# A change to a kernel

A Trainium2 kernel in Tile. Each change is traced through the code before it is run; then its result is given, and at the end why.

## The inputs

From the reference program:

~~~python
D_MODEL = 1024
BATCH = 1
SEQ = 256
DEPTH = 2
CHUNK = 64
Q_BLOCK = 128
NORM_EPS = 1e-6
NEG_INF = -1e30
N_EVEN = (DEPTH + 1) // 2
N_ODD = DEPTH // 2
RWKV_HEAD_DIM = 64
RWKV_WIDTH = D_MODEL // 2
RWKV_HEADS = RWKV_WIDTH // RWKV_HEAD_DIM
DECAY_LORA = 64
ICLR_LORA = 64
GATE_LORA = 160
RWKV_GN_EPS = 1e-5 * RWKV_HEAD_DIM
RWKV_SPLITS = (RWKV_WIDTH, 2 * RWKV_WIDTH, 3 * RWKV_WIDTH,
               3 * RWKV_WIDTH + DECAY_LORA, 3 * RWKV_WIDTH + DECAY_LORA + ICLR_LORA)
RWKV_COLS = 3 * RWKV_WIDTH + DECAY_LORA + ICLR_LORA + GATE_LORA
S5_WIDTH = D_MODEL - RWKV_WIDTH
S5_GROUP = 16
S5_GROUPS = S5_WIDTH // S5_GROUP
S5_STATE = 64
S5_DT_MIN = 1e-3
S5_DT_MAX = 1e-1
IN_COLS = RWKV_COLS + S5_WIDTH
MIX_WIDTH = RWKV_WIDTH + S5_WIDTH
DIFF_HEAD_DIM = 64
DIFF_V_DIM = 2 * DIFF_HEAD_DIM
DIFF_HEADS = D_MODEL // DIFF_V_DIM
DIFF_WIDTH = DIFF_HEADS * DIFF_V_DIM
MEM_LEN = 256
MEM_HEADS = 4
MEM_HEAD_DIM = D_MODEL // MEM_HEADS
D_FF = 2816
N_EXPERTS = 8
TOP_K = 2
def setup_inputs(seed=0):
    out = dict(first_inputs(seed))
    for name, value in second_inputs(seed + 1).items():
        if name != "x":
            out[name + "_2"] = value
    return out
def setup_inputs(seed=0):
    import zlib
    import numpy as np
    out = dict(_drawn_inputs(seed))
    spreads = {}
    factors = {'norm_xattn': 4.273,
     'norm_mem': 4.042,
     'xa_q_gain': 4.222,
     'xa_k_gain': 3.902,
     'rw_k_k': 8.0,
     's5_lam_re': 64.0,
     's5_b_glu': 2.932,
     'da_lam_q1': 4.105,
     'norm1_g_2': 5.443,
     'q_norm_g_2': 48.912,
     'k_norm_g_2': 44.296,
     'sg_norm_g_2': 64.0,
     'norm2_g_2': 21.605,
     'moe_b_router': 4.763,
     'sg_b_2': 8.0}
    for name, (base, spread) in spreads.items():
        noise = np.random.default_rng([zlib.crc32(name.encode()), seed]).standard_normal(out[name].shape)
        drawn = base * np.exp(spread * noise) if base else spread * noise
        out[name] = jnp.asarray(drawn.astype(out[name].dtype))
    for name, factor in factors.items():
        out[name] = (out[name] * factor).astype(out[name].dtype)
    return out
~~~

## The kernel

This version passes the check below. Parts that the changes do not touch are left out, as marked.

~~~python
import math
from contextlib import ExitStack
import numpy as np
import concourse.bass as bass
import concourse.tile as tile
from concourse import mybir
from concourse.masks import make_identity
F32 = mybir.dt.float32
F32R = mybir.dt.float32r
I32 = mybir.dt.int32
U32 = mybir.dt.uint32
AF = mybir.ActivationFunctionType
ALU = mybir.AluOpType
AX = mybir.AxisListType.X
PSUM = bass.MemoryType.PSUM
EPS = 1e-6
NEG = -1e30
PHASES = ["mix0", "xa0", "ff0", "mix1", "xa1", "ff1", "b0", "bf0", "b1", "bf1"]
JB = 2
LX = 2
LD = 3
LB = 3
LM = 3
SD = 2
RQ = 9
RQ2 = 4
SC = 0
# ... lines 28 to 33 stand in the diff
NE = 6
NP = 2
NR = 1
NM = 1
ZN = 2
EI = 2
SE = 2
SG = 1
WBUF = (6, 6, 1024)
BUFS = {"mix0": (3, 2, 1024)}
ZB = ["WA", "G0", "k0", "r0", "v0", "k1", "r1", "v1", "u0", "u1", "u2", "u3", "k2", "r2", "v2", "k3", "r3", "v3", "G1", "Z"]
def s_tiles(blocks):
    a = np.stack(blocks).reshape(len(blocks) // 2, 2, 8, 128, 128)
    return np.ascontiguousarray(a.transpose(0, 3, 1, 2, 4)).reshape(-1, 128, 2048)
def m_tiles(w):
    n = w.shape[1] // 512
    k = w.shape[0] // 512
    a = w.reshape(k, 4, 128, n, 512).transpose(3, 0, 2, 1, 4)
    return np.ascontiguousarray(a).reshape(n * k, 128, 2048)
def d_tiles(w):
    a = w.reshape(-1, 2, 128, 1024).transpose(0, 2, 1, 3)
    return np.ascontiguousarray(a).reshape(-1, 128, 2048)
def col_blocks(w):
    return [w[:, i:i + 128] for i in range(0, w.shape[1], 128)]
def tok(a):
    return np.ascontiguousarray(a.reshape(2, 128, -1).transpose(1, 0, 2))
def layout(I, phases):
    A = {}
    cols, off = [], {}
    def col(name, v):
        v = np.asarray(v, np.float32).reshape(-1, 128).T
        off[name] = (sum(c.shape[1] for c in cols), v.shape[1])
        cols.append(v)
    def dup(v):
        return np.concatenate([v, v])
    A["x"] = tok(I["x"][0])
    A["mem"] = tok(I["mem"][0])
    for l in range(2):
        for n in ("norm_mix", "norm_xattn", "norm_mem", "norm_ffn"):
            col(n + str(l), I[n][l])
        for n in ("xa_q_gain", "xa_k_gain"):
            col(n + str(l), I[n][l])
    for l in range(2):
        A["w_kv%d" % l] = m_tiles(I["xa_w_kv"][l])
        A["w_q%d" % l] = m_tiles(I["xa_w_q"][l])
# ... lines 79 to 174 left out
def build(tc, dram, off, out, phases):
    nc = tc.nc
    ctx = ExitStack()
    cp = ctx.enter_context(tc.tile_pool(name="cp", bufs=1))
# ... lines 179 to 181 left out
    pp = ctx.enter_context(tc.tile_pool(name="pp", bufs=1, space=PSUM))
# ... lines 183 to 208 left out
    np_ = ctx.enter_context(tc.tile_pool(name="np", bufs=1, side="right", reuse_waits="tile"))
# ... lines 210 to 236 left out
    def drive(*gens, bg=iter(()), slow=iter(()), every=1):
        nonlocal rounds
        gens = list(gens)
        while gens:
            for g in list(gens):
                try:
                    next(g)
                except StopIteration:
                    gens.remove(g)
            rounds += 1
            if rounds % every == 0:
                next(slow, None)
            if pace is None:
                next(bg, None)
            else:
                with tc.issue_after(pace.ins):
                    next(bg, None)
    def every(g, n):
        while True:
            for _ in range(n):
                next(g, None)
# ... lines 258 to 264 left out
    def idle(n):
        for _ in range(n):
            yield
    def chain(*fns):
        for f in fns:
            yield from f
    def mm3(ps, ah, al, bh, bl, st, sp):
        T.matmul(ps, ah, bh, start=st, stop=False)
        T.matmul(ps, ah, bl, start=False, stop=False)
        T.matmul(ps, al, bh, start=False, stop=sp)
# ... lines 275 to 311 left out
    def norm_new(gain, tag="C", xp=None):
        p = xp or np_
# ... lines 314 to 327 left out
        ps = psA((128, 4, 128), tag)
# ... lines 329 to 351 left out
    def norm_end(nm):
        hi, lo, ss, gain, tag = nm[:5]
        n = 1024 // (junk_at or (ap, 512))[1]
        while n > 1:
# ... lines 356 to 363 left out
    def norm_T(x, gain, tag="C", xp=None):
# ... lines 365 to 368 left out
        nm = norm_new(gain, tag, xp)
# ... lines 370 to 376 left out
        ps = psC((128, 2, 128))
# ... lines 378 to 383 left out
    def proj_M(xh, xl, name, c, tag=None):
        ps = [psA(tag=tag) for _ in range(2)]
        for j in range(2):
            w = wt(name, 2 * c + j)
            for kk in range(4):
                k = 4 * j + kk
                for t in range(2):
                    ts = slice(t * 128, t * 128 + 128)
                    mm3(ps[t], xh[:, k, ts], xl[:, k, ts], *w(kk * 512, 512), k == 0, k == 7)
                yield
        return ps
    def run(g):
        while True:
            try:
                next(g)
            except StopIteration as e:
                return e.value
    def down_acc(y, xh, xl, name, i, first, last):
        w = wt(name, i)
        for kk in range(2):
            k = 2 * i + kk
            for n in range(2):
                for t in range(2):
                    ts = slice(t * 128, t * 128 + 128)
                    mm3(y[t][n], xh(k)[:, ts], xl(k)[:, ts], *w(kk * 1024 + n * 512, 512),
                        k == 2 * first, k == 2 * last + 1)
    def down_last(y, xh, xl, name, tiles):
        nonlocal ready
        w = [wt(name, j) for j in tiles]
        nm = norm_new(nxt) if nxt else None
        tr = []
        for g, (n, t) in enumerate(((0, 0), (0, 1), (1, 0), (1, 1))):
            s = slice(n * 512, n * 512 + 512)
            ts = slice(t * 128, t * 128 + 128)
            with tc.issue_after(tr[g - 2].ins) if nm and g >= 2 else ExitStack():
                for j, wj in zip(tiles, w):
                    for kk in range(2):
                        k = 2 * j + kk
                        mm3(y[t][n], xh(k)[:, ts], xl(k)[:, ts], *wj(kk * 1024 + n * 512, 512), False, k == 2 * tiles[-1] + 1)
            V.tensor_tensor(h[:, t, s], y[t][n], h[:, t, s], op=ALU.add)
            if nm:
                tr.append(norm_part(nm, ht, n, t))
            else:
                nc.sync.dma_start(out[t * 128:t * 128 + 128, s], h[:, t, s])
        if nm:
            ready = norm_end(nm)
    def out_proj(xh, xl, name, last=2, order=(0, 1, 2, 3)):
        y = [[psA(tag=g) for _ in range(2)] for g in "AD"]
# ... lines 432 to 439 stand in the diff
            m = [m2[:, t] for t in range(2)]
        for t in range(2):
            nc.sync.dma_start(m[t], dram("mem")[:, t])
        xh, xl, rm = norm_T(m, "norm_mem%d" % l, tag, xp)
# ... lines 444 to 452 stand in the diff
                for a in range(2):
                    s = slice(a * 256, a * 256 + 256)
                    V.tensor_scalar(kn[t][:, s], kn[t][:, s], ks[t][:, a:a + 1], None, op0=ALU.mult)
                pt = psC((128, 4, 128))
                for b in range(4):
                    T.transpose(pt[:, b], kn[t][:, b * 128:(b + 1) * 128], ident)
                for b in range(2):
# ... lines 460 to 466 stand in the diff
                for kk in range(4):
                    k = 4 * j + kk
                    for t in range(2):
                        ts = slice(t * 128, t * 128 + 128)
                        wh, wl = w(kk * 512, 512)
                        mm3(ps[t], xh[:, k, ts], xl[:, k, ts], wh, wl, k == 0, k == 7)
                    yield
                if pend:
                    heads_T(*pend)
                    pend = None
            if c >= 2:
                for t in range(2):
                    S.activation(v[:, t, (c - 2) * 512:(c - 1) * 512], ps[t], AF.Copy, scale=rm[t])
                continue
            kn = [st.tile([128, 512], F32, tag="kn", name="kn", bufs=2) for _ in range(2)]
            for t in range(2):
                S.copy(kn[t], ps[t])
# ... lines 484 to 493 stand in the diff
            if st is None:
                j = ap.tile([128, 512], F32, tag="junk", name="hj", bufs=JB)
            else:
                j = st.tile([128, 256], F32, tag="junk", name="hj", bufs=JB if st is ap else 1)
            if nh <= 2:
                for a in range(nh):
                    jj = j if st is not None else j[:, a * d:(a + 1) * d]
                    x = src[t][:, a * d:(a + 1) * d]
                    S.activation(jj, x, AF.Square, accum_out=ss[:, t, a:a + 1])
            else:
                S.activation(j[:, :nh * d], src[t][:, :nh * d], AF.Square)
# ... lines 505 to 517 stand in the diff
            rq = head_norm([q[:, t] for t in range(2)], rm, 2, 256)
            qT = ap.tile([128, 4, 256], F32, tag="qT", name="qT", bufs=2)
            for b2 in range(2):
                pt = psC((128, 2, 2, 128))
                for a in range(2):
                    for t in range(2):
                        b = 2 * b2 + a
                        T.transpose(pt[:, a, t], q[:, t, b * 128:(b + 1) * 128], ident)
                S.copy(qT[:, 2 * b2:2 * b2 + 2].rearrange("p a t -> p (a t)"), pt.rearrange("p a t c -> p (a t c)"))
            yield
            pT = ap.tile([128, 2, 2, 256], F32, tag="pT", name="pT", bufs=2)
            for t in range(2):
                sc = psB((128, 2, 256))
                for a in range(2):
                    for d in range(2):
                        T.matmul(sc[:, a], qT[:, 2 * a + d, t * 128:(t + 1) * 128], kT[:, 4 * c + 2 * a + d],
                                 start=d == 0, stop=d == 1)
                nm = ap.tile([128, 2], F32, tag="nm", name="nm", bufs=2)
                V.tensor_reduce(nm, sc, axis=AX, op=ALU.max, negate=True)
                nb = ap.tile([128, 2], F32, tag="nb", name="nb", bufs=2)
                V.tensor_tensor(nb, nm, rq[t], op=ALU.mult)
                p = ap.tile([128, 2, 256], F32, tag="p", name="p", bufs=2)
                sm = ap.tile([128, 2], F32, tag="sm", name="sm", bufs=2)
                for a in range(2):
                    S.activation(p[:, a], sc[:, a], AF.Exp, bias=nb[:, a:a + 1], scale=rq[t][:, a:a + 1],
                                 accum_out=sm[:, a:a + 1])
                rc = ap.tile([128, 2], F32, tag="rc", name="rc", bufs=2)
                V.reciprocal(rc, sm)
                for a in range(2):
                    V.tensor_scalar(p[:, a], p[:, a], rc[:, a:a + 1], None, op0=ALU.mult)
                yield
                pt = psC((128, 2, 2, 128))
                for a in range(2):
                    for m in range(2):
                        T.transpose(pt[:, a, m], p[:, a, m * 128:(m + 1) * 128], ident)
                V.tensor_copy(pT[:, :, :, t * 128:(t + 1) * 128], pt)
                yield
            for b2 in range(2):
                po = psA((128, 2, 256), XP[c]) if XP[c] else psB((128, 2, 256))
                for a in range(2):
                    b = 2 * b2 + a
                    for m in range(2):
                        T.matmul(po[:, a], v[:, m, c * 512 + b * 128:c * 512 + (b + 1) * 128], pT[:, b // 2, m],
                                 start=m == 0, stop=m == 1)
                s = slice(4 * c + 2 * b2, 4 * c + 2 * b2 + 2)
# ... lines 563 to 569 stand in the diff
        xh, xl, rm = norm_T(ht, "norm_mix1")
        dist = ap.tile([128, 384], F32, name="dist")
        S.dma_start(dist, dram("dist"))
        dr = ap.tile([128, 384], F32R, name="dr")
        G.tensor_scalar(dr, dist, 1.0, None, op0=ALU.mult)
        si = ap.tile([128, 8, 128], F32R, name="si")
        for i in range(8):
            G.tensor_scalar(si[:, i], ident, 2.0 ** -(i + 1), None, op0=ALU.mult)
        ones = ap.tile([128, 128], F32, name="ones")
        G.memset(ones, 1.0)
        lp = ap.tile([128, 2], F32, name="lp")
        V.tensor_tensor(lp[:, 0:1], col("lam_q1"), col("lam_k1"), op=ALU.mult)
        V.tensor_tensor(lp[:, 1:2], col("lam_q2"), col("lam_k2"), op=ALU.mult)
        pl = psC()
        T.matmul(pl[:, :2], ones, lp, start=True, stop=True)
        le = ap.tile([128, 2], F32, name="le")
        S.activation(le, pl[:, :2], AF.Exp)
        nlam = ap.tile([128, 1], F32, name="nlam")
        V.tensor_tensor(nlam, le[:, 1:2], le[:, 0:1], op=ALU.subtract)
        V.tensor_scalar(nlam, nlam, -linit, None, op0=ALU.add)
        gk = ap.tile([128, 1], F32, name="dgk")
        V.scalar_tensor_tensor(gk, col("da_q_gain"), 0.125, col("da_k_gain"), op0=ALU.mult, op1=ALU.mult)
        gs = ap.tile([128, 1], F32, name="dgs")
        V.tensor_scalar(gs, col("da_sub_gain"), 1.0 - linit, None, op0=ALU.mult)
        oh = ap.tile([128, 8, 256], F32R, name="oTh")
        ol = ap.tile([128, 8, 256], F32R, name="oTl")
        def qk(c, scale):
            ps = yield from proj_M(xh, xl, "w_qkv", c, tags[0])
            qn = ap.tile([128, 2, 512], F32, tag="qn", name="qn", bufs=2)
            for t in range(2):
                S.copy(qn[:, t], ps[t])
            rq = head_norm([qn[:, t] for t in range(2)], rm, 8, 64)
            for t in range(2):
                q3 = qn[:, t].rearrange("p (a b) -> p a b", a=8)
                V.tensor_tensor(q3, q3, rq[t][:, :, None].to_broadcast([128, 8, 64]), op=ALU.mult)
            yield
            qT = ap.tile([128, 4, 256], F32, tag="dqT" if scale is None else "dkT", name="dqT", bufs=2)
            for b2 in range(2):
                pt = psC((128, 2, 2, 128))
                for a in range(2):
                    for t in range(2):
                        b = 2 * b2 + a
# ... lines 612 to 619 left out
        def qkv(c):
            qT = yield from qk(c, None)
            kT = yield from qk(2 + c, gk)
            ps = yield from proj_M(xh, xl, "w_qkv", 4 + c, tags[0])
# ... lines 624 to 626 left out
            qkvs[c] = (qT, kT, v)
        def attn(c):
            qT, kT, v = qkvs[c]
            po = [psA((128, 4, 128), "A") for _ in range(2)]
            for i2 in range(2):
                pts = [psC((128, 3, 128)) for _ in range(2)]
                for t in range(2):
                    n = 128 * (t + 1)
                    sc = [psB((128, 2, 256)) for _ in range(2)]
                    for x in range(2):
# ... lines 637 to 639 left out
                        for a in range(2):
                            g = slice(64 * a, 64 * a + 64)
                            pm = T.matmul(sc[a][:, x, :n], qT[g, i, t * 128:t * 128 + 128], kT[g, i, :n],
# ... lines 643 to 658 left out
                    yield pm
                    for x in range(2):
                        for m in range(t + 1):
                            pm = T.transpose(pts[x][:, t + m], p[:, 0, x, m * 128:(m + 1) * 128], ident)
                    yield pm
                for x in range(2):
                    i = 2 * i2 + x
                    at = ap.tile([128, 3, 128], F32, tag="at", name="at", bufs=2)
                    S.copy(at, pts[x])
                    hs = slice(i * 128, i * 128 + 128)
                    T.matmul(po[0][:, i], at[:, 0], v[:, 0, hs], start=True, stop=True)
                    T.matmul(po[1][:, i], at[:, 1], v[:, 0, hs], start=True, stop=False)
                    pm = T.matmul(po[1][:, i], at[:, 2], v[:, 1, hs], start=False, stop=True)
                yield pm
            ss = ap.tile([128, 2, 4], F32, tag="oss", name="oss", bufs=2)
            ons = []
            for t in range(2):
                on = ap.tile([128, 4, 128], F32, tag="qn", name="on", bufs=2)
                S.copy(on, po[t])
                j = ap.tile([128, 512], F32, tag="junk", name="hj", bufs=JB)
                S.activation(j, on.rearrange("p a b -> p (a b)"), AF.Square)
                V.tensor_reduce(ss[:, t], j.rearrange("p (a b) -> p a b", a=4), axis=AX, op=ALU.add)
                ons.append(on)
            ro2 = rms_of(ss.rearrange("p t n -> p (t n)"), 8, 128, EPS)
            yield None
            for t in range(2):
                on, ro = ons[t], ro2[:, 4 * t:4 * t + 4]
                V.tensor_tensor(on, on, ro[:, :, None].to_broadcast([128, 4, 128]), op=ALU.mult)
                pt = psC((128, 4, 128))
                for i in range(4):
                    pm = T.transpose(pt[:, i], on[:, i], ident)
                split(oh[:, 4 * c:4 * c + 4, t * 128:(t + 1) * 128], ol[:, 4 * c:4 * c + 4, t * 128:(t + 1) * 128],
                      pt, gs)
                yield pm
        def paced(g):
            nonlocal pace
            for pm in g:
                pace = None
                yield
        tags, qkvs = [None], {}
        for _ in qkv(0):
# ... lines 700 to 706 stand in the diff
        drive(paced(attn(0)), bg=every(bg, R0))
        drive(bg)
        pace = None
        drive(paced(attn(1)), bg=every(kv, R1))
        drive(kv)
        pace = None
        out_proj(oh, ol, "w_dao", LD)
    def conv3(ps, l, name, b):
        o = ap.tile([128, 256], F32, tag=name, name=name, bufs=4)
        w = [col("%s%d_%d" % (name, l, i), b) for i in range(3)]
        S.activation(o, ps, AF.Copy, scale=w[1])
        V.scalar_tensor_tensor(o[:, 1:], ps[:, :255], w[0], o[:, 1:], op0=ALU.mult, op1=ALU.add)
        V.scalar_tensor_tensor(o[:, :255], ps[:, 1:], w[2], o[:, :255], op0=ALU.mult, op1=ALU.add)
        return o
    def block2(l):
        wn = "w_in%d" % l
        xh, xl, rm = norm_T(ht, "norm1_%d" % l)
        rope = ap.tile([128, 2, 2, 64], F32, name="rope")
        S.dma_start(rope.rearrange("p a b c -> p (a b c)"), dram("rope").rearrange("p a b -> p (a b)"))
        rows = ap.tile([128, 512], F32, name="rows")
        S.dma_start(rows, dram("rows%d" % l))
        sgw = ap.tile([128, 4, 128], F32, name="sgw")
        S.dma_start(sgw.rearrange("p a b -> p (a b)"), dram("sgw%d" % l))
        cg = ap.tile([128, 2, 2, 64], F32, name="cg")
        sg = ap.tile([128, 2, 2, 64], F32, name="sg")
        G.tensor_scalar(rows[:, :128], rows[:, :128], 0.125, None, op0=ALU.mult)
        for i in range(2):
            gr = rows[:, i * 128:i * 128 + 64]
            gw = rows[:, i * 128 + 64:i * 128 + 128]
            G.tensor_tensor(cg[:, i], rope[:, :, 0], gr[:, None, :].to_broadcast([128, 2, 64]), op=ALU.mult)
            G.tensor_tensor(sg[:, i], rope[:, :, 1], gw[:, None, :].to_broadcast([128, 2, 64]), op=ALU.mult)
        mh = ap.tile([128, 8, 256], F32R, name="oTh")
        ml = ap.tile([128, 8, 256], F32R, name="oTl")
        def rotate(out, ps, i, t, n):
            x = ps.rearrange("p (n a f c) -> p n a f c", n=n, a=2, f=2)
            c = cg[:, i, t][:, None, :].to_broadcast([128, n, 64])
            s = sg[:, i, t].rearrange("p (a f c) -> p a f c", a=2, f=2)
            sw = ap.tile([128, n, 2, 2, 16], F32, tag="sw%d" % n, name="sw", bufs=2)
            for f in range(2):
                V.tensor_tensor(sw[:, :, :, f], x[:, :, :, 1 - f],
                                s[:, None, :, f].to_broadcast([128, n, 2, 16]), op=ALU.mult)
            V.tensor_tensor(out, ps.rearrange("p (n c) -> p n c", n=n), c, op=ALU.mult)
            V.tensor_tensor(out, out, sw.rearrange("p n a f c -> p n (a f c)"), op=ALU.add)
        psq = run(proj_M(xh, xl, wn, 0))
# ... lines 751 to 757 left out
        psk = run(proj_M(xh, xl, wn, 1))
# ... lines 759 to 780 left out
        kT = ap.tile([128, 2, 256], F32, name="bkT")
        def attn():
# ... lines 783 to 786 left out
            S.copy(kT.rearrange("p g t -> p (g t)"), pt.rearrange("p g t c -> p (g t c)"))
            yield
            def soft(g, t):
                sc = [psB((128, 2, 256)) if t == 0 else psA((128, 2, 256), "D") for _ in range(2)]
                for b in range(2):
                    for x in range(2):
                        r = slice(64 * x, 64 * x + 64)
                        T.matmul(sc[x][:, b], qT[r, 2 * g + b, t * 128:t * 128 + 128], kT[r, g], start=True, stop=True)
# ... lines 795 to 831 left out
            for u in [(g, t) for g in range(2) for t in range(2)] + [None, None]:
# ... lines 833 to 835 left out
                if len(pend) > 1 or not u and pend:
                    e = pend.pop(0)
                    yield from turn(*e)
# ... lines 839 to 841 left out
        def rest():
            pss = yield from proj_M(xh, xl, wn, 2, "A")
# ... lines 844 to 852 left out
            psx = yield from proj_M(xh, xl, wn, 3, "A")
# ... lines 854 to 861 left out
                    T.matmul(pg[:, t, i], sgw[:, i], vn[:, t, i * 64:(i + 1) * 64], start=True, stop=True)
            for t in range(2):
                V.tensor_tensor(go[:, t].rearrange("p (a b) -> p a b", a=4), pg[:, t],
                                colr("sg_b%d" % l)[:, :, None].to_broadcast([128, 4, 64]), op=ALU.add)
                V.tensor_tensor(go[:, t], go[:, t], su[:, t], op=ALU.mult)
            yield
            pt = psC((128, 2, 2, 128))
            for b in range(2):
                for t in range(2):
                    T.transpose(pt[:, b, t], go[:, t, b * 128:(b + 1) * 128], ident)
            split(mh[:, 4:6].rearrange("p a t -> p (a t)"), ml[:, 4:6].rearrange("p a t -> p (a t)"),
                  pt.rearrange("p a t c -> p (a t c)"))
            yield
            for b in range(2):
                pt = psC((128, 2, 2, 128))
                for t in range(2):
                    T.transpose(pt[:, 0, t], cx[:, t, b * 128:(b + 1) * 128], ident)
                    T.transpose(pt[:, 1, t], cb[:, t, b * 128:(b + 1) * 128], ident)
                o = conv3(pt[:, 0].rearrange("p t c -> p (t c)"), l, "conv", b)
                V.tensor_tensor(o, o, pt[:, 1].rearrange("p t c -> p (t c)"), op=ALU.mult)
                split(mh[:, 6 + b], ml[:, 6 + b], o)
                yield
        f = rest()
        drive(attn(), bg=every(f, RB))
        drive(f)
        out_proj(mh, ml, "w_out%d" % l, LB, (2, 3, 0, 1))
    def mix0():
        nonlocal junk_at
        with tc.tile_pool(name="z", bufs=1, reuse_waits="tile") as zp:
            rrow = zp.tile([128, 256], F32, name="rrow")
            yab = zp.tile([128, 8, 256], F32, tag="yab", name="yab", bufs=1)
            uT = zp.tile([128, 4, 256], F32, name="uT")
            def zpair(i):
                w = wt("w_z", i)
                for b in range(2):
                    n = ZB[2 * i + b]
                    if n == "Z":
                        continue
                    ps = psA((128, 256), "A")
                    for k in range(8):
                        mm3(ps, *w((b * 8 + k) * 128, 128), xh[:, k], xl[:, k], k == 0, k == 7)
                        if k == 3:
# ... lines 904 to 910 stand in the diff
                xh, xl, rm = norm_T(ht, "norm_mix0", xp=zxp)
                bcast_row(rm, zp, rrow)
                with tc.tile_pool(name="s5prep", bufs=1, reuse_waits="tile") as sp:
                    s5c = s5_prep(zp, sp)
                def s5():
                    zx.close()
                    sp = s5x.enter_context(tc.tile_pool(name="s5", bufs=1, side="right", reuse_waits="tile"))
                    yield from s5_table(sp, s5c)
                    yield from s5_main(sp, s5c, yab, uT)
                rwkv(rp, zpair, yab, uT, rrow, s5())
                s5x.close()
            with tc.tile_pool(name="mo", bufs=1, reuse_waits="tile") as sp:
                junk_at = (sp, 512)
                s5_glu(sp, s5c, yab)
                mh = sp.tile([128, 8, 256], F32R, name="mh")
                ml = sp.tile([128, 8, 256], F32R, name="ml")
                for k in range(8):
                    split(mh[:, k], ml[:, k], yab[:, k])
                out_proj(mh, ml, "w_hyo", LM)
                junk_at = None
    def rwkv(rp, zpair, ya, uT, rrow, s5g):
        def load(name, n, rows=128):
            t = rp.tile([rows, n], F32, name=name)
            S.dma_start(t, dram(name))
            return t
        rwc = load("rwc", 962)
        wau, gu0, gu1 = load("wau", 512), load("gu0", 512), load("gu1", 512, 32)
        mAR, lm, eye = rwc[:, :128], rwc[:, 128:512], rwc[:, 512:576]
        smask, hsel, hblk = rwc[:, 576:832], rwc[:, 832:834], rwc[:, 834:962]
        om = rp.tile([128, 15], F32, name="om")
        V.tensor_scalar(om, colr("mu"), -1.0, 1.0, op0=ALU.mult, op1=ALU.add)
        oka = rp.tile([128, 4], F32, name="oka")
        V.tensor_scalar(oka, colr("rw_k_a"), -1.0, 1.0, op0=ALU.mult, op1=ALU.add)
        hw0 = rp.tile([128, 8], F32, name="hw0")
        V.tensor_scalar(hw0[:, :4], colr("rw_w0"), 0.5, None, op0=ALU.mult)
        V.tensor_scalar(hw0[:, 4:], colr("rw_a0"), 0.5, None, op0=ALU.mult)
        blocks = [n for n in ZB if n[0] not in "uZ"]
        zero = rp.tile([128, 128], F32, name="zero")
        G.memset(zero, 0.0)
        eyeb = eye[:, None, :].to_broadcast([128, 4, 64])
        mb = mAR[:, None, :].to_broadcast([128, 4, 128])
        def lmb(j):
            return lm[:, j * 64:(j + 1) * 64][:, None, :].to_broadcast([128, 4, 64])
        def e(name, shape=(128, 256)):
            return rp.tile(list(shape), F32, tag="e", name=name, bufs=NE)
        def t2(name, shape, n=2):
            return mp.tile(list(shape), F32, tag=name, name=name, bufs=n)
        def t3(name, shape, n=2):
            return rp.tile(list(shape), F32, tag=name, name=name, bufs=n)
        def shift(n, ps, o):
            i = blocks.index(n)
            zs = e("zs")
            V.tensor_tensor(zs, ps, rrow, op=ALU.mult)
            S.activation(o, zs, AF.Copy, scale=om[:, i:i + 1])
            V.scalar_tensor_tensor(o[:, 1:], zs[:, :255], col("mu", i), o[:, 1:], op0=ALU.mult, op1=ALU.add)
            return o
        z = {}
        def zgen():
            for i in range(len(ZB) // 2):
                for r in zpair(i):
                    if r is not None:
                        m, ps = r
                        if m[0] == "u":
                            V.tensor_tensor(uT[:, int(m[1])], ps, rrow, op=ALU.mult)
                            z[m] = None
                        else:
                            o = rp.tile([128, 256], F32, tag="z" + m[0], name="z" + m, bufs={"W": 1, "G": 2, "v": 4}.get(m[0], 3))
                            z[m] = shift(m, ps, o)
                            if m == "WA":
                                S.activation(o[:64], o[:64], AF.Tanh)
                            elif m[0] == "G":
                                S.activation(o, o, AF.Tanh, scale=0.5)
                                G.tensor_scalar(o, o, 0.5, 0.5, op0=ALU.mult, op1=ALU.add)
                    yield
# ... lines 985 to 991 stand in the diff
                next(zg)
            return z[n]
        ROWQ = ((0, 0), (1, 1), (0, 1), (1, 0))
        ROWH = ((0, 0), (1, 1), (1, 0), (0, 1))
        QQ = ((0, 0), (0, 1), (1, 0), (1, 1))
        half = (slice(0, 64), slice(64, 128))
        def blocks_of(order, *fns):
            nonlocal pace
            for c2 in range(2):
                for pair in (order[:2], order[2:]):
                    for fn in fns:
                        for hh, q in pair:
                            pace = fn(2 * c2 + q, 2 * hh + c2, half[hh], half[q], hh, q, c2) or pace
        def turn(out, x):
            nonlocal pace
            for c2 in range(2):
                pace = T.transpose(out(c2), x(c2), ident)
        def two(c2):
            return slice(2 * c2, 2 * c2 + 2)
        def ch(x):
            return x.rearrange("p (c t) -> p c t", c=4)
        cdec = -0.5 * math.exp(-0.5)
        st = {}
        def ew(p):
            wa = need("WA")
            k, r, v = need("k%d" % p), need("r%d" % p), need("v%d" % p)
            ps = slice(p * 128, p * 128 + 128)
            pw = psB((128, 256))
            T.matmul(pw, wau[:64, ps], wa[:64], start=True, stop=True)
            pa = psB((128, 256))
            T.matmul(pa, wau[64:, ps], wa[64:], start=True, stop=True)
            th = e("th")
            S.activation(th, pw, AF.Tanh, scale=0.5, bias=hw0[:, p:p + 1])
            G.tensor_scalar(th, th, 1.0, None, op0=ALU.add)
            kq, sq = e("kq"), e("sq")
            S.activation(sq, k, AF.Square, scale=col("rw_k_k", p))
            S.activation(kq, k, AF.Copy, scale=col("rw_k_k", p))
            a = e("a")
            S.activation(a, pa, AF.Tanh, scale=0.5, bias=hw0[:, 4 + p:5 + p])
            G.tensor_scalar(a, a, 0.5, 0.5, op0=ALU.mult, op1=ALU.add)
            pn = psC((128, 2, 2))
# ... lines 1033 to 1036 left out
            D = t3("D", (128, 4, 65), 4)
            G.memset(D[:, :, 0:1], 1.0)
            S.activation(D[:, :, 1:], ch(th), AF.Exp, scale=cdec)
# ... lines 1040 to 1043 left out
            yield from idle(EI)
# ... lines 1045 to 1050 left out
            KR = t3("KR", (128, 2, 4, 64), NP)
            V.tensor_tensor(KR[:, 0], ch(kq), D[:, :, :64], op=ALU.mult)
            V.tensor_tensor(KR[:, 1], ch(r), D[:, :, 1:], op=ALU.mult)
# ... lines 1054 to 1066 left out
            st[p] = (D, KR, b, kt, v)
            yield
        def mat(p):
            D, KR, b, kt, v = st[p]
# ... lines 1071 to 1146 left out
            for q in range(2):
                S.copy(MT[:, q::2], pm[q][:, 0])
                V.tensor_tensor(ST[:, q + 1:4:2], pm[q][:, 2, :2 - q], D[:, q:3:2, 64:65].to_broadcast([128, 2 - q, 64]), op=ALU.mult)
                V.tensor_tensor(HT[:, q::2], pm[q][:, 1], KR[:, 1, q::2], op=ALU.add)
            yield
            for c in range(1, 3):
# ... lines 1153 to 1155 left out
                V.scalar_tensor_tensor(ST[:, c + 1], pS, D[:, c, 64:65], ST[:, c + 1], op0=ALU.mult, op1=ALU.add)
# ... lines 1157 to 1193 left out
        def slow():
            while "u3" not in z or len(z) < 19:
                yield
            yield from s5g
# ... lines 1198 to 1201 left out
        drive(ew(0), ew(1))
        next(kv)
        mp = mctx.enter_context(tc.tile_pool(name="mat", bufs=1, reuse_waits="tile"))
        drive(chain(mat(0), mat(2)), chain(idle(SG), mat(1), mat(3)), chain(ew(2), ew(3)),
              bg=chain(every_n(zrest(), ZN), kv), slow=slow, every=SE)
        drive(kv)
        drive(slow)
# ... lines 1209 to 1337 left out
        pc, ps = q["pw"][7]
# ... lines 1339 to 1416 left out
    def moe():
# ... lines 1418 to 1468 left out
        def gather(cs, first=False):
# ... lines 1470 to 1474 left out
            xh = ap.tile([128, 8, 2, 128], F32R, tag="xeh", name="xeh", bufs=2)
            xl = ap.tile([128, 8, 2, 128], F32R, tag="xel", name="xel", bufs=2)
            for k2 in range(4):
# ... lines 1478 to 1485 left out
                for a in range(2):
                    k = 2 * k2 + a
                    split(xh[:, k, :n], xl[:, k, :n], pt[:, a, :n], col("norm_ffn1", k))
# ... lines 1489 to 1500 left out
            return xh, xl, ot, rs
        def expert(base, xh, xl, ot, rs, x, g, scatter=None, mid=None, first=False):
# ... lines 1503 to 1511 left out
            for c in range(7):
                pg, pu = [psA(tag=a) for a in "AD"] if first and c == 0 else [psB(), psB()]
                for m, ps in ((0, pg), (1, pu)):
                    for jj in range(2):
                        w = wt("w_moe", base + (c * 6 + m * 2 + jj))
                        for kk in range(4):
                            k = 4 * jj + kk
                            mm3(ps, xh[:, k, x], xl[:, k, x], *w(kk * 512, 512), k == 0, k == 7)
# ... lines 1520 to 1566 left out
    def ffn(l):
        xh, xl, rm = norm_T(ht, "norm_ffn0" if l is None else "norm2_%d" % l)
# ... lines 1569 to 1571 left out
        def t256(name, bufs=2):
# ... lines 1573 to 1575 left out
        for kh in range(2):
            for j in range(2):
                for b in range(2):
                    for k in range(4 * kh, 4 * kh + 4):
                        mm3(first[j][b], *w2[j]((b * 8 + k) * 128, 128), xh[:, k], xl[:, k], k == 0, k == 7)
        y = [[psA(tag=g) for _ in range(2)] for g in "AD"]
        for j in range(22):
            if j < 2:
                ps = first[j]
            else:
                w = wt(wu, j)
                pj = psB((128, 2, 256))
                ps = [pj[:, b] for b in range(2)]
                for b in range(2):
                    for k in range(8):
                        mm3(ps[b], *w((b * 8 + k) * 128, 128), xh[:, k], xl[:, k], k == 0, k == 7)
            if j >= 3 and j % 2 == 1 and j < 21:
                down_acc(y, lambda k: hts[k][0], lambda k: hts[k][1], wd, j // 2 - 1, 0, -1)
            g, u, th = t256("fg"), t256("fu"), t256("th")
            V.tensor_tensor(g, ps[0], rrow, op=ALU.mult)
            if l is None:
                V.scalar_tensor_tensor(u, ps[1], 0.5, rrow, op0=ALU.mult, op1=ALU.mult)
            else:
                V.tensor_tensor(u, ps[1], rrow, op=ALU.mult)
                g, u = conv3(g, l, "fconv", j), conv3(u, l, "fconv", 22 + j)
            S.activation(th, g, AF.Tanh, scale=0.5)
            V.scalar_tensor_tensor(th, th, 1.0, g, op0=ALU.add, op1=ALU.mult)
            V.scalar_tensor_tensor(th, th, 1.0 if l is None else 0.5, u, op0=ALU.mult, op1=ALU.mult)
            hh = ap.tile([128, 256], F32R, tag="hh", name="hh", bufs=6)
            hl = ap.tile([128, 256], F32R, tag="hl", name="hl", bufs=6)
            split(hh, hl, th)
            hts[j] = (hh, hl)
        down_last(y, lambda k: hts[k][0], lambda k: hts[k][1], wd, (9, 10))
    gains = {"xa0": "norm_xattn0", "ff0": "norm_ffn0", "mix1": "norm_mix1", "xa1": "norm_xattn1", "ff1": "norm_ffn1",
             "b0": "norm1_0", "bf0": "norm2_0", "b1": "norm1_1", "bf1": "norm2_1"}
    rqx = None
    for pi, ph in enumerate(phases):
        nxt = gains[phases[pi + 1]] if pi + 1 < len(phases) else None
        if BUFS.get(ph, WBUF) != (nraw, nw, rawc):
            if wp is not None:
                wctx.close()
            wctx = ExitStack()
            nraw, nw, rawc = BUFS.get(ph, WBUF)
            wp = wctx.enter_context(tc.tile_pool(name="wp", bufs=1, reuse_waits="tile"))
        if ph in ("xa1", "ff1") and rqx is None:
            rqx = ExitStack()
            rqn = rqx.enter_context(tc.tile_pool(name="rq", bufs=1, reuse_waits="tile"))
        if ph == "ff1":
            rq, raw_i = (rqn, rqx.enter_context(
                tc.tile_pool(name="rq2", bufs=1, side="right", reuse_waits="tile"))), -1
        with tc.tile_pool(name=ph, bufs=1, reuse_waits="tile") as ap:
            if ph == "mix0":
# ... lines 1628 to 1637 stand in the diff
            elif ph == "ff0":
                ffn(None)
            elif ph == "ff1":
                moe()
                rq = None
            elif ph in ("b0", "b1"):
                block2(int(ph[1]))
            elif ph in ("bf0", "bf1"):
                ffn(int(ph[2]))
        if ph == "ff1" or ph == "xa1" and "ff1" not in phases:
            rqx.close()
    wctx.close()
    for l in mem_ctx:
        mem_ctx[l].close()
    if phases[-1] == "ff1":
        nc.sync.dma_start(out.rearrange("(t p) d -> p t d", p=128), h)
    ctx.close()
def make(inputs, phases=PHASES):
    import concourse.bacc as bacc
    I = {k: np.asarray(v) for k, v in inputs.items()}
    A, off = layout(I, phases)
    nc = bacc.Bacc("TRN2", target_bir_lowering=False, num_devices=1)
    aps = {}
    def dram(name):
        if name not in aps:
            a = A[name]
            aps[name] = nc.dram_tensor("in_" + name, a.shape, mybir.dt.from_np(a.dtype), kind="ExternalInput").ap()
        return aps[name]
    out = nc.dram_tensor("out", (256, 1024), F32, kind="ExternalOutput").ap()
    with tile.TileContext(nc, schedule_with_timeline_sim=True) as tc:
        build(tc, dram, off, out, phases)
    return nc, {"in_" + n: A[n] for n in aps}
def kernel(**inputs):
    from concourse.bass_utils import run_bass_kernel_spmd
    nc, arrays = make(inputs)
    r = run_bass_kernel_spmd(nc, [arrays], core_ids=[0])
    return r.results[0]["out"].reshape(1, 256, 1024)
~~~

## The check

Each version is built for the chip and then run in the instruction-level simulator with its race detector on. The run must end, and the outputs must be finite and agree with the reference within bounds. A version can fail by a data race, a semaphore race, a deadlock, NaN or inf, wrong values, a read of memory that it has not written, or a refusal by the build. The simulator fills memory that was never written with NaN and refuses most reads of bytes that still belong to an earlier tile. Tile gives a tile its slot at its first write; tiles of one tag take their slots in the order in which the code first writes them, while other ready work may be reordered; a deadlock over slots is found when the kernel is built. The race detector takes semaphore waits and drains, with what follows from them, as order. Queue order serves between TensorE's matmuls and transposes, except in the row-tile case below; on another engine it does not order a compute instruction's write after an earlier compute instruction's read, whatever the distance. It also counts as data races, when nothing orders them, two engines on one PSUM bank and 32-partition quadrant, reads included; two matmuls from different row tiles of one tiling mode into one bank and quadrant; and two Pool instructions in which different Q7 cores both read or both write the same 16 partitions, the cores being counted from each operand's start partition. A wait on an engine's compute instruction covers its earlier compute instructions. Most reads of SBUF or PSUM bytes last written under another tensor's name are refused, padding included.

## Change 1, to the kernel above

~~~diff
--- before.py
+++ after.py
@@ -28,6 +28,7 @@
 GC = 3
 RB = 2
 XI, XP = 8, ('A', None)
+XK = 9
 KV_ORD = ((0, 1, 2, 3), (0, 2, 1, 3))
 R0 = 2
 R1 = 2
@@ -432,8 +433,8 @@
         for i in order[:last]:
             down_acc(y, lambda k: xh[:, k], lambda k: xl[:, k], name, i, order[0], -1)
         down_last(y, lambda k: xh[:, k], lambda k: xl[:, k], name, order[last:])
-    mem_state, mem_pools, mem_ctx = {}, {}, {}
-    def mem_kv(l, tag, st, xp=None):
+    mem_state, mem_ctx = {}, {}
+    def mem_kv(l, tag, st, xp=None, order=None):
         m = [wp.tile([128, 1024], F32, tag="raw", name="mem", bufs=nraw) for _ in range(2)] if rawc == 1024 else None
         if m is None:
             m2 = wp.tile([128, 2, 1024], F32, tag="raw", name="mem", bufs=nraw)
@@ -444,9 +445,7 @@
         gk = ap.tile([128, 2], F32, tag="gk", name="gk", bufs=1)
         V.scalar_tensor_tensor(gk, colr("xa_q_gain%d" % l), 1.0 / 16.0, colr("xa_k_gain%d" % l),
                                op0=ALU.mult, op1=ALU.mult)
-        p = mem_pools[l]
-        kT, v = p.tile([128, 8, 256], F32, name="kT"), p.tile([128, 2, 1024], F32, name="v")
-        mem_state[l] = (kT, v)
+        kT, v = mem_state.get((l, "k")), mem_state.get((l, "v"))
         yield
         def heads_T(c, kn, ks):
             for t in range(2):
@@ -460,7 +459,7 @@
                     S.activation(kT[:, 4 * c + b:4 * c + 4:2, t * 128:t * 128 + 128], pt[:, b::2], AF.Copy,
                                  scale=gk[:, b:b + 1])
         pend = None
-        for c in KV_ORD[l]:
+        for c in order or KV_ORD[l]:
             ps = [psA(tag=tag) for _ in range(2)]
             for j in range(2):
                 w = wt("w_kv%d" % l, 2 * c + j)
@@ -484,10 +483,11 @@
             pend = (c, kn, head_norm(kn, rm, 2, 256, st))
         if pend:
             heads_T(*pend)
-    def open_kv(l):
-        mem_ctx[l] = ExitStack()
-        mem_pools[l] = mem_ctx[l].enter_context(
-            tc.tile_pool(name="kv%d" % l, bufs=1, side="right", reuse_waits="tile"))
+    def open_kv(l, part):
+        mem_ctx.setdefault(l, ExitStack())
+        p = mem_ctx[l].enter_context(
+            tc.tile_pool(name="kv%d%s" % (l, part), bufs=1, side="right", reuse_waits="tile"))
+        mem_state[l, part] = p.tile([128, 8, 256] if part == "k" else [128, 2, 1024], F32, name="kT" if part == "k" else "v")
     def head_norm(src, rm, nh, d, st=None):
         ss = ap.tile([128, 2, nh], F32, tag="hn%d" % nh, name="hn", bufs=2)
         for t in range(2):
@@ -505,13 +505,13 @@
                 V.tensor_reduce(ss[:, t], j[:, :nh * d].rearrange("p (a b) -> p a b", b=d), axis=AX, op=ALU.add)
         z = rms_fold(ss, nh, d, EPS, rm)
         return [z[:, t] for t in range(2)]
-    def xattn(l):
-        kT, v = mem_state[l]
+    def xattn(l, kv=None):
+        kT, v = mem_state[l, "k"], mem_state[l, "v"]
         xh, xl, rm = norm_T(ht, "norm_xattn%d" % l)
         oh = ap.tile([128, 8, 256], F32R, tag="oTh", name="oTh", bufs=1)
         ol = ap.tile([128, 8, 256], F32R, tag="oTl", name="oTl", bufs=1)
         def attn(c):
-            ps = yield from proj_M(xh, xl, "w_q%d" % l, c)
+            ps = yield from proj_M(xh, xl, "w_q%d" % l, c, "A" if kv else None)
             q = ap.tile([128, 2, 512], F32, tag="q", name="q", bufs=2)
             for t in range(2):
                 S.copy(q[:, t], ps[t])
@@ -563,7 +563,11 @@
                 split(oh[:, s].rearrange("p a t -> p (a t)"), ol[:, s].rearrange("p a t -> p (a t)"),
                       po.rearrange("p a t -> p (a t)"))
                 yield
-        drive(attn(0), chain(idle(XI), attn(1)))
+        if kv:
+            next(kv)
+        fill = chain(idle(XK), kv or ())
+        drive(attn(0), chain(idle(XI), attn(1)), bg=fill)
+        drive(fill)
         out_proj(oh, ol, "w_o%d" % l, LX)
     def diff_attn():
         linit = 0.8 - 0.6 * math.exp(-0.3)
@@ -700,7 +704,8 @@
             pass
         tags[0] = "D"
         pace = None
-        open_kv(1)
+        open_kv(1, "k")
+        open_kv(1, "v")
         kv = mem_kv(1, "D", ap, ap)
         next(kv)
         bg = qkv(1)
@@ -904,7 +909,7 @@
                             yield None
                     yield n, ps
             with tc.tile_pool(name="rw", bufs=1, reuse_waits="tile") as rp:
-                open_kv(0)
+                open_kv(0, "k")
                 zx, s5x = ExitStack(), ExitStack()
                 zxp = zx.enter_context(tc.tile_pool(name="zx", bufs=1, side="right", reuse_waits="tile"))
                 junk_at = (zxp, 512)
@@ -985,7 +990,7 @@
         zg = zgen()
         nonlocal junk_at
         junk_at = (rp, 256)
-        kv = mem_kv(0, "D", rp)
+        kv = mem_kv(0, "D", rp, order=(0, 1))
         mctx = ExitStack()
         def need(n):
             while n not in z:
@@ -1628,10 +1633,15 @@
                 mix0()
             elif ph in ("xa0", "xa1"):
                 l = int(ph[2])
-                if l not in mem_state:
-                    open_kv(l)
+                if (l, "k") not in mem_state:
+                    open_kv(l, "k")
+                    open_kv(l, "v")
                     drive(mem_kv(l, "D", ap, ap))
-                xattn(l)
+                if (l, "v") not in mem_state:
+                    open_kv(l, "v")
+                    xattn(l, mem_kv(l, "D", ap, ap, (2, 3)))
+                else:
+                    xattn(l)
                 mem_ctx[l].close()
             elif ph == "mix1":
                 diff_attn()
~~~

### Trace

1. Hunks in order.
   - `XK = 9` is a new idle count.
   - `mem_kv` gains `order`, and takes `kT, v` from `mem_state.get((l, "k"))` and `mem_state.get((l, "v"))` instead of allocating them.
   - The loop runs over `order or KV_ORD[l]`.
   - `open_kv(l, part)` opens one right-side pool per part, kT `[128, 8, 256]` or v `[128, 2, 1024]`, 8 KiB each.
   - `xattn(l, kv=None)` projects q on tag "A" when kv is given, calls `next(kv)`, and passes `fill = chain(idle(XK), kv or ())` as `bg`, then drains it.
   - `diff_attn` opens both parts. `mix0` opens only "k", and rwkv runs `order=(0, 1)`.
   - The phase loop opens "v" for xa0 and passes `mem_kv(l, "D", ap, ap, (2, 3))`.

2. Is the K half complete after rwkv? With `order=(0, 1)`, c=0 computes kn and sets `pend`. During c=1, `heads_T(*pend)` writes the kT entries `4 * c + b` and `4 * c + b + 2` for b 0 and 1, which are entries 0 to 3. After the loop, `if pend: heads_T(*pend)` writes entries 4 to 7 for c=1. Each call covers t 0 and 1, so both 128-column halves of kT are filled. `v` is None there, but it is used only under `if c >= 2`, which never holds. `drive(kv)` in rwkv drains the generator. kT is therefore written in full under its own name before xa0.

3. Do the pools nest? kv0k opens in mix0 before zx and s5, both on the right, and these close inside mix0. kv0v opens in xa0 after kv0k, and one ExitStack per layer closes v first and then k. For layer 1 both parts open together in mix1 and close at the end of xa1. `mem_ctx.setdefault` keeps the first stack, and the closing loop over `mem_ctx` finds emptied stacks. The order is last in, first out.

4. Does xa0 have the space? The ap pool there gains what `norm_T` places for mem, about 16 KiB for xh and xl, two kn-free iterations (kn is not allocated for c>=2), and a small gk. mix0 loses 8 KiB of v. The bodies of `wt`, `norm_new` and `cp` are left out, so no total can be formed. Nothing printed shows an overflow.

5. Tag "A" in xattn: attn(0)'s two projection tiles are copied out in round 9 by `S.copy(q[:, t], ps[t])`, and attn(1) then takes two A tiles. attn(0) wants `psA((128, 2, 256), XP[c])` with tag "A" while attn(1) is still projecting. Can that lock? The remaining matmuls of attn(1) accumulate into tiles that already hold slots and do not read anything from `po`. They may be issued ahead of the waiting matmul. No cycle appears from the printed lines, although the slot counts in `psA` are left out.

6. Who writes v before `T.matmul(po[:, a], v[:, m, ...], ...)` reads it? The tile is created by `open_kv(l, "v")` in xa0 and has no contents. The only writer is `S.activation(v[:, t, (c - 2) * 512:(c - 1) * 512], ps[t], AF.Copy, scale=rm[t])`, inside the kv generator. The code order of the two has to be counted, because Tile derives its dependencies from the order in which accesses are traced.

7. First the kv side. `next(kv)` before the drive runs up to the first bare `yield`, past the gains and `kT, v = ...`, and writes nothing to v. In `drive`, `bg` advances once per round, after all gens.
   - `idle(9)` takes rounds 1 to 9.
   - Round 10 enters c=2: two D tiles, w for j=0, kk=0, then yield.
   - Rounds 10 to 13 are j=0, and rounds 14 to 17 are j=1.
   - Round 18 resumes after the last yield, finds no pend, and only then issues the two activations writing v columns 0 to 511. It then enters c=3, kk=0.
   - c=3 yields in rounds 18 to 25, so v columns 512 to 1023 are written in round 26 at the earliest, or in `drive(fill)`.

8. Now attn(0), one step per round.
   - Rounds 1 to 8: `proj_M` yields once per kk, 2 × 4 = 8.
   - Round 9: q copies, head_norm, qT, yield.
   - Round 10: scores for t=0. Round 11: transposes into pT for t=0.
   - Round 12: scores for t=1. Round 13: transposes for t=1.
   - Round 14: b2=0, a=0, m=0 issues the matmul with stationary `v[:, 0, 0:128]`. The loop goes on to `v[:, 1, 0:128]` and columns 128 to 255.
   - Round 15: b2=1 reads columns 256 to 511.
   
   The gens run before bg, and even counting bg first, round 14 is four rounds ahead of round 18.

9. Could something delay those reads until after the writes? `pace` has no assignment in `attn` here, and `issue_after` would only add edges to bg instructions. `drive(fill)` comes after both attn generators end. The write traced in round 18 is a later writer of bytes already read, so Tile would order it as a write after a read and not as the producer. In program terms the reads at round 14 have no writer at all: the v tile is new to xa0 and rwkv wrote none of it. The local `v` tiles in `diff_attn` and rwkv are other tiles, in other pools.

10. attn(1) for comparison: idle to round 8, projection in rounds 9 to 16, qT in round 17, scores and transposes in rounds 18 to 21, and po in round 22 reading columns 512 to 767. Those are written in round 26 at the earliest, so the second half is early too. The old code had kv finished in full before `xattn` was entered.

11. The remaining places. The second `norm_T` of mem recomputes rm, so `scale=rm[t]` is defined. gk is computed again but unused for c 2 and 3. In `out_proj`, `y` takes A and D after `drive(fill)`, so D is free by then. xa1 runs with kv=None and `fill` is only idle steps, while mix1 has drained layer 1's kv before `out_proj`. These hold.

12. Weighing: the certain fault on every schedule is that xa0's first value matmuls read the v tile four rounds before its first write is traced. That is a read of memory never written, which the simulator holds as NaN or as another tile's bytes. A refusal by the builder over a tile read before it has a slot is a smaller possibility, and NaN in outputs would only be a consequence. The forecast is an unwritten read.

Verdict before the run: it reads memory that it has not written, or goes out of bounds (chance of passing: 4 in 100).

### Result

The version read memory that it had not written, or went out of bounds.

~~~text
RuntimeError: Attempt to read data for sbuf tensor v_4161 (id: 553) accessed memory that's potentially conflicting with
  - R_3221 (line 1349, 
~~~

## Trying a fix

Steps 6 to 9 already found this fault. The tensor `v_4161` is the v tile that `open_kv(l, "v")` places for xa0, and `R_3221` is what its unwritten bytes still belong to. Step 10 names the same slip for `attn(1)`. The message is cut after `line 1349`. `XK` must put both writes ahead of their reads.

~~~diff
--- before.py
+++ after.py
@@ -29,5 +29,5 @@
 RB = 2
 XI, XP = 8, ('A', None)
-XK = 9
+XK = 4
 KV_ORD = ((0, 1, 2, 3), (0, 2, 1, 3))
 R0 = 2
~~~

With four idle rounds, `kv` projects c=2 in rounds 5 to 12 and writes v in round 13, before the reads of round 14. The c=3 half is written in round 21, before round 22. Each margin is one round, but tracing is deterministic. The new dependency of `po` on D-tag projections could expose a slot cycle with tag "A", whose counts are left out; none shows in the printed lines. Pool space does not change. Chance of passing: 87 in 100.

The patched version passed the check.

The pass confirms that the early reads of v were the fault and that the new tag "A" waits close no slot cycle; the patched version was not run on a chip. The patch cures the fault by issuing both writes before their reads, and adds no further order. It gives up five of the nine idle rounds, so the projections for v start earlier within `attn(0)`. The margin is one round in each half, and a change of `XI` or of a `yield` would need a new count.

## Why change 1 failed

The deciding rule is the check's: most reads of bytes that still belong to an earlier tile are refused, and this matmul's read of v is one. By itself, Tile orders a read only behind a write that the code has already issued. Before the change, `drive(mem_kv(l, "D", ap, ap))` or the drain in rwkv finished v before `xattn` was entered. A chip would be harmed too: by the code, nothing makes the matmul wait for the copy, and it would multiply leftover bytes.

The trace in hindsight. Steps 6 to 8 decided it: one writer of v, first write in round 18, first read in round 14. Recounting gives the same rounds, and step 10's 22 against 26 also holds. Steps 4 and 5 left open the space in xa0 and the slot counts of tag "A", both resting on left-out lines; the failing run shows that the build got through both. Step 12's smaller possibility, a refusal by the builder, did not occur. The second early read, that of `attn(1)` in step 10, was not shown by a run of its own. In the patched version the same constant moves its write to round 21, ahead of round 22.

To carry over. When a producer that used to finish beforehand becomes a background generator advanced once per round, count the round of each first write against the round of each first read in code order.
